# A change to a kernel

A Trainium2 kernel in Tile. Each change is traced through the code before it is run; then its result is given, and at the end why.

## The inputs

From the reference program:

~~~python
D_MODEL = 1024
BATCH = 1
SEQ = 512
DEPTH = 1
CTX_LEN = 256
GRID_W = 64
N_HEADS = 8
HEAD_DIM = 64
D_ATT = N_HEADS * HEAD_DIM
WIN_ROWS_MAX = 8
WIN_COLS = 16
D_CONV = 512
CONV_WIDTH = 31
N_GROUPS = 4
EXPERTS_PER_GROUP = 8
N_EXPERTS = N_GROUPS * EXPERTS_PER_GROUP
TOP_K_IN_GROUP = 2
D_EXPERT = 512
MOE_BLOCK = 128
NORM_EPS = 1e-6
NEG_INF = -1e30
Q0 = 0
K0 = Q0 + D_ATT
V0 = K0 + D_ATT
GLU0 = V0 + D_ATT
GA0 = GLU0 + 2 * D_CONV
GB0 = GA0 + D_MODEL
D_IN = GB0 + D_MODEL
CHUNK = 64
Q_BLOCK = 2 * CHUNK
N_FOX_HEADS = 8
N_SB_HEADS = 8
FOX_WIDTH = N_FOX_HEADS * HEAD_DIM
SB_WIDTH = N_SB_HEADS * HEAD_DIM
MIX_WIDTH = FOX_WIDTH + SB_WIDTH
IN_COLS = 3 * FOX_WIDTH + N_FOX_HEADS + 3 * SB_WIDTH
PEER_HEADS = 8
PEER_N_KEYS = 128
PEER_N_EXPERTS = PEER_N_KEYS * PEER_N_KEYS
PEER_TOPK = 16
PEER_D_KEY = 256
PEER_HALF = PEER_D_KEY // 2
PEER_TOKEN_BLOCK = 128
N_MOD = 6
EPS = 1e-6
_drawn_inputs = setup_inputs
def setup_inputs(seed=0):
    out = dict(first_inputs(seed))
    for name, value in second_inputs(seed + 1).items():
        if name != "x":
            out[name + "_2"] = value
    return out
def setup_inputs(seed=0):
    import zlib
    import numpy as np
    out = dict(_drawn_inputs(seed))
    spreads = {}
    factors = {'b_mod': 3.417,
     'norm_mix': 6.575,
     'rpb': 8.0,
     'conv_b': 7.935,
     'conv_ln_g': 7.16,
     'conv_ln_b': 8.0,
     'norm_ffn': 3.116,
     'b_router_group': 6.872,
     'b_router_expert': 8.0}
    for name, (base, spread) in spreads.items():
        noise = np.random.default_rng([zlib.crc32(name.encode()), seed]).standard_normal(out[name].shape)
        drawn = base * np.exp(spread * noise) if base else spread * noise
        out[name] = __import__('jax').numpy.asarray(drawn.astype(out[name].dtype))
    for name, factor in factors.items():
        out[name] = (out[name] * factor).astype(out[name].dtype)
    return out
~~~

## The kernel

This version passes the check below. Parts that the changes do not touch are left out, as marked.

~~~python
import itertools
from contextlib import ExitStack
import numpy as np
import concourse.bass as bass
import concourse.tile as tile
from concourse import mybir
from concourse.bass import ds
F32 = mybir.dt.float32
F32R = mybir.dt.float32r
BF = mybir.dt.bfloat16
I32 = mybir.dt.int32
U32 = mybir.dt.uint32
# ... lines 13 to 16 left out
T = 512
D = 1024
KD = 8
# ... lines 20 to 70 left out
class Loader:
    def __init__(self, nc):
# ... lines 73 to 76 left out
        self.next = 0
# ... lines 78 to 84 left out
    def pump(self):
        while self.next < len(self.units):
            key, ap, allowed = self.units[self.next]
# ... lines 88 to 100 left out
            self.next += 1
# ... lines 102 to 105 left out
    def free(self, key):
        self.live.pop(key)[1] = False
        for _, _, fifo in self.pools.values():
# ... lines 109 to 111 left out
class Splitter:
# ... lines 113 to 134 left out
    def pump(self, limit):
        while self.todo and len(self.ready) < limit:
            if self.todo[0] is None:
                return
            key, k, k0, k1, lo, hi, last = self.todo[0]
# ... lines 140 to 143 left out
            H, L = [self.pool.tile([128, k1 - k0, hi - lo], F32R, name=t, tag=t, bufs=self.ahead + 1) for t in self.tags]
            self.ready.append((key, H, L))
            self.kern.nc.scalar.copy(H, v)
            self.late.append((key, H, L, v, last))
            if not self.defer:
                self.lows()
    def lows(self):
        late, self.late = self.late, []
        for key, H, L, v, last in late:
            (self.kern.nc.vector if self.low == "v" else self.kern.nc.gpsimd).tensor_tensor(
                out=L, in0=v, in1=H, op=OP.subtract)
            if last:
# ... lines 156 to 165 left out
class Rms:
    def __init__(self, kern, ps, sm, x, n, nk=8, w=None, wide=1, square=True, slots=None, cstag="cssb",
                 tag="cs"):
        self.k, self.ps, self.sm, self.x, self.n, self.nk, self.wide = kern, ps, sm, x, n, nk, wide
        self.w = w or (lambda k: kern.one)
        self.square, self.slots, self.cstag = square, slots, cstag
        self.pt = ps.tile([128, n * 128], F32, name="cs", tag=tag, bufs=1)
# ... lines 173 to 188 left out
    def mm(self, k):
# ... lines 190 to 192 left out
        for k in self.pend:
            j = 32 * (k % 4)
            self.k.nc.tensor.matmul(self.pt[j:j + 32], self.w(k), self.q.pop(k), start=k < 4, stop=k >= self.nk - 4,
                                    skip_group_check=True)
# ... lines 197 to 202 left out
    def finish(self, sel="msel"):
        nc, n = self.k.nc, self.n
        sb = self.sm.tile([128, n * 128], F32, name="cssb", tag=self.cstag, bufs=1)
        nc.scalar.copy(sb, self.pt)
# ... lines 207 to 211 left out
class Fill:
# ... lines 213 to 216 left out
    def run(self, us):
        self.credit += us
        while self.credit > 0:
            c = next(self.g, None)
# ... lines 221 to 228 left out
class Kern:
# ... lines 230 to 240 left out
    def c(self, k):
        a, b = CST[k]
        return self.cst[:, a:b]
    def p(self, k):
        a, b = PRM[k]
        return self.prm[:, a:b]
    def evac(self, out, in_, eng=None):
# ... lines 248 to 252 left out
        else:
            self.nc.scalar.copy(out, in_)
    def split(self, H, L, x, low="v"):
        self.nc.scalar.copy(H, x)
        (self.nc.vector if low == "v" else self.nc.gpsimd).tensor_tensor(out=L, in0=x, in1=H, op=OP.subtract)
    def mm3(self, ps, a, b, start, stop, skip=False):
        te = self.nc.tensor
        te.matmul(ps, a[0], b[0], start=start, stop=False, skip_group_check=skip)
        te.matmul(ps, a[0], b[1], start=False, stop=False, skip_group_check=skip)
        te.matmul(ps, a[1], b[0], start=False, stop=stop, skip_group_check=skip)
    def rstd_ln(self, r, ss, scale, bias, val=None):
        V = self.nc.vector
# ... lines 265 to 272 left out
        V.tensor_tensor(out=t, in0=r, in1=r, op=OP.mult)
        V.tensor_tensor(out=t, in0=t, in1=y, op=OP.mult)
        V.scalar_tensor_tensor(r, t, 1.5, r, op0=OP.add, op1=OP.mult)
    def row_bcast(self, bc, r, n, width=1):
        g = 128 // width
        for j in range(n):
            for w in range(width):
                c = j * width + w
                self.nc.tensor.matmul(bc[w * g:(w + 1) * g, j * 128:(j + 1) * 128],
                                      r[:, c:c + 1].to_broadcast([128, g]), self.c("ident"), start=True, stop=True,
                                      skip_group_check=True)
    def rms_rows(self, sm, ss, n, name="rr", d=D):
# ... lines 285 to 287 left out
    def rms_pre(self, ps, sm, tag="bc", bufs=2):
# ... lines 289 to 293 left out
    def spread(self, ps, r, n, tag="bc", bufs=2):
# ... lines 295 to 297 left out
    def modulated(self, sm, x, bc, n, a, sh, H, L, hf=None, ks=range(KD), each=lambda k: None):
        nc = self.nc
        def low(k, t):
            if hf is None:
                nc.vector.scalar_tensor_tensor(L[:, k], t, sh[:, k:k + 1], H[:, k], op0=OP.add, op1=OP.subtract)
            elif H is not None:
                nc.vector.tensor_tensor(out=L[:, k], in0=hf[:, k], in1=H[:, k], op=OP.subtract)
        last = None
        for k in ks:
            t = sm.tile([128, n * 128], F32, name="mt", tag="sq", bufs=2)
            nc.vector.scalar_tensor_tensor(t, x[:, k], a[:, k:k + 1], bc, op0=OP.mult, op1=OP.mult)
            if last:
                low(*last)
            if hf is not None:
                nc.scalar.activation(hf[:, k], t, AF.Identity, bias=sh[:, k:k + 1])
                if H is not None:
                    nc.scalar.copy(H[:, k], hf[:, k])
# ... lines 315 to 317 left out
            last = (k, t)
        low(*last)
    def run(self):
        nc, tc, ap = self.nc, self.tc, self.ap
        with ExitStack() as es:
            cp = es.enter_context(tc.tile_pool(name="const", bufs=1))
# ... lines 324 to 327 left out
            self.cst = cp.tile([128, NCST], F32, name="cst")
            self.prm = cp.tile([128, NPRM], F32, name="prm")
# ... lines 330 to 336 left out
            self.eps = cp.tile([128, 1], F32, name="eps")
            nc.vector.memset(self.eps, EPS)
            self.eps2 = cp.tile([128, 1], F32, name="eps2")
            nc.vector.memset(self.eps2, EPS * EPS)
            self.pre = cp.tile([128, 4], F32, name="pre")
            self.newt = cp.tile([128, 8], F32, name="newt")
            self.pre2 = cp.tile([128, 4], F32, name="pre2")
            self.one = cp.tile([128, 32], F32, name="one")
            nc.vector.memset(self.one, 0.0)
            nc.vector.memset(self.one[:, 0:1], 1.0)
            self.mod1 = cp.tile([128, 48, 2], F32, name="mod1")
            self.mod2 = cp.tile([128, 48], F32, name="mod2")
# ... lines 349 to 354 stand in the diff
            order = ["b1", "moe", "att2", "peer"]
            i0 = order.index(self.start) if self.start else 0
            i1 = order.index(self.stop) if self.stop else len(order) - 1
            if self.start:
                self.debug_start()
            for s in order[i0:i1 + 1]:
                getattr(self, "do_" + s)()
                self.tap(s, self.xT) if s != "peer" else None
    def plan(self):
# ... lines 364 to 411 left out
        if "att2" in on:
            m2 = 8
            for u in range(12):
                ld.add(("in2", u), ap["w_in2"][u])
                (sp.add_cols if u % 6 < 4 else sp.add_rows)(("in2", u), 8, 2)
                for _ in range((0, 2, 2, 2, 2, 2, 3, 1, 1, 1, 0, 0)[u]):
# ... lines 418 to 448 left out
        for n in ("ao", "co", "wo"):
            for m in range(8):
                plan.append((n, m))
                if n == "wo":
                    plan.append(("m2", m))
        return plan
    def mod_start(self, pool):
        nc = self.nc
# ... lines 457 to 462 stand in the diff
        w = self.ld.get((which, u)).rearrange("p (k n) -> p k n", k=8)
        cs = self.cs1
        pt = ps.tile([128, 512], F32, name="pt", tag=tag, bufs=bufs)
        for k in range(8):
            j = k % 4
            nc.tensor.matmul(pt[32 * j:32 * j + 32, :256], cs[:, k, :], w[:, k, :], start=k < 4, stop=k >= 4,
                             skip_group_check=True)
        self.ld.free((which, u))
        self.mod_flush(ps, pt)
        sb = sm.tile([128, 256], F32, name="modsb", tag="modsb", bufs=2)
        nc.scalar.copy(sb, pt[:, :256])
        self.mod_pend = (which, u, sb)
    def mod_flush(self, ps, pt=None, tag="mod", bufs=1):
# ... lines 476 to 479 left out
        self.mod_pend = None
        if pt is None:
            pt = ps.tile([128, 512], F32, name="pt", tag=tag, bufs=bufs)
        pm = pt[:, 256:260].rearrange("p (a b) -> p a b", b=2)
        for h in range(2):
            nc.tensor.matmul(pm[:, h, :], sb[:, h * 128:(h + 1) * 128], self.c("msel"), start=True, stop=True)
        nc.scalar.copy(self.mod1[:, 2 * u:2 * u + 2, :], pm)
    def mod_row(self, pool, i, load=True):
# ... lines 488 to 493 stand in the diff
        w = self.ld.get((which, u)).rearrange("p (b n) -> p b n", b=2)
        for b in range(2):
            o = self.mod1[:, 2 * u + b, 0:1] if which == "m1" else self.mod2[:, 2 * u + b:2 * u + b + 1]
            self.nc.vector.scalar_tensor_tensor(w[:, b], w[:, b], 1.0, self.crow, op0=OP.mult,
                                                op1=OP.mult, accum_out=o)
        self.ld.free((which, u))
    def mod_bias(self, which, a, b):
        V = self.nc.vector
        o = slice(2 * a, 2 * b)
        if which == "m1":
            n = 2 if b <= 8 else 1
            V.tensor_tensor(out=self.mod1[:, o, :n], in0=self.mod1[:, o, :n],
                            in1=self.p("b_mod")[:, o].unsqueeze(2).to_broadcast([128, 2 * (b - a), n]), op=OP.add)
# ... lines 507 to 510 left out
    def debug_start(self):
        nc = self.nc
        with ExitStack() as es:
# ... lines 514 to 516 left out
            self.mod_row(sm, 0)
            nc.scalar.activation(self.crow, self.crow, AF.Silu)
# ... lines 519 to 524 left out
            nc.gpsimd.dma_start(out=self.crow, in_=ap["crow"][:, D:])
            nc.scalar.activation(self.crow, self.crow, AF.Silu)
# ... lines 527 to 533 left out
        if self.start in ("moe", "peer"):
            with self.tc.tile_pool(name="psd2", bufs=1, space=PSUM) as ps, self.tc.tile_pool(name="smd2", bufs=1) as sm:
                self.rstd_ln(self.pre, Rms(self, ps, sm, self.xT, 4).all()[:, :, 0], 1.0 / D, self.eps, EPS)
            self.have = True
    def do_b1(self):
        nc, tc, ap = self.nc, self.tc, self.ap
        V = nc.vector
        with ExitStack() as es:
            hp = es.enter_context(tc.tile_pool(name="h", bufs=1))
            sm = es.enter_context(tc.tile_pool(name="sm", bufs=1))
# ... lines 544 to 546 left out
            cv = es.enter_context(tc.tile_pool(name="cv", bufs=1))
# ... lines 548 to 552 left out
            with ExitStack() as e2:
# ... lines 554 to 556 left out
                with tc.tile_pool(name="ps1", bufs=1, space=PSUM) as ps, tc.tile_pool(name="w0", bufs=1) as w0:
                    self.mod_start(w0)
                    nc.scalar.preload_act_table_set("natural_log_exp_and_others")
                    self.mod_row(sm, 0, False)
# ... lines 561 to 572 left out
    def project1(self, hcp, extra, ps, sm, x, h, qT, kT, v):
# ... lines 574 to 583 left out
        pts = [ps.tile([128, T], F32, name="pt", tag="fl", bufs=4) for m in range(4)]
        def part(k, ms=range(4)):
            for m in ms:
                H, L = w[m]
# ... lines 588 to 639 left out
        def keys(w, m, lat):
            pt = ps.tile([128, T], F32, name="pt", tag="fl", bufs=4)[:, :T if lat else CTX]
# ... lines 642 to 644 left out
            nc.scalar.copy(kT[:, m - 4, 0 if lat else T:T if lat else T + CTX], pt)
        nc.scalar.activation(self.crow, self.crow, AF.Silu)
        nc.scalar.preload_act_table_set("natural_log_exp_and_others")
# ... lines 648 to 657 left out
        for n, _ in enumerate(self.value_steps(("in", 4), ps, h, v, hc, (("fl", 4, 1),))):
# ... lines 659 to 663 left out
    def load_bias(self, hd, n):
        nc = self.nc
        for i in range(hd, hd + n):
            nc.gpsimd.dma_start(out=self.bias[:, i % 4], in_=self.ap["rpbx"][i])
        for i in range(hd, hd + n):
            nc.gpsimd.tensor_tensor(out=self.bias[:, i % 4], in0=self.bias[:, i % 4],
                                    in1=self.c("band").unsqueeze(1).to_broadcast([128, 14, 64]), op=OP.add)
    def conv_steps(self, u_t, y):
        V = self.nc.vector
# ... lines 673 to 682 left out
    def value_steps(self, key, ps, h, v, hc=None, tags=(("fl", 2, 1),)):
        n = 6 if hc is not None else 4
        for u in range(2):
            k0 = (key[0], key[1] + u)
            w = [self.sp.get(k0), self.sp.get(k0, pump=False)]
            for j0 in range(0, n, 2):
                tg, nb, banks = tags[(n // 2 * u + j0 // 2) % len(tags)]
                pv = ps.tile([128, banks * 512], F32, name="pvv", tag=tg, bufs=nb)
                pv = pv[:, :512].rearrange("p (j n) -> p j n", j=2)
                for j in range(j0, j0 + 2):
                    s = h if j < 4 else hc
                    o = (j % 4) * 128
                    for k in range(8):
                        H, L = w[k // 4]
                        self.mm3(pv[:, j - j0], (s[0][:, k, o:o + 128], s[1][:, k, o:o + 128]),
# ... lines 698 to 700 left out
                self.evac(v[:, j0:j0 + 2, u * 256:(u + 1) * 256], pv)
    def dmaj_steps(self, key, h, ps, out, kn=8, tag="fl", pump=True):
        H, L = self.sp.get(key, pump)
        pt = ps.tile([128, T], F32, name="pt", tag=tag, bufs=2)
# ... lines 705 to 708 left out
    def dmaj(self, key, h, ps, kn=8):
        H, L = self.sp.get(key)
        pt = ps.tile([128, T], F32, name="pt", tag="mm", bufs=2)
# ... lines 712 to 714 left out
    def attention1(self, h, qT, kT, v, u_t, g_t, gA, conv, sm):
        nc, tc, ap = self.nc, self.tc, self.ap
        V = nc.vector
        with tc.tile_pool(name="a1", bufs=1) as a1, tc.tile_pool(name="ps2", bufs=1, space=PSUM) as ps:
            glus = []
            def glu(m):
                def out(pt):
                    nc.scalar.copy(u_t[:, m, 15:15 + T] if m < 4 else g_t[:, m - 4], pt)
                    glus.append(m)
                return self.dmaj_steps(("in", 6 + m // 2), h, ps, out)
            def glu_end(ms):
# ... lines 726 to 729 left out
                nc.scalar.preload_act_table_set("natural_log_exp_and_others")
            def gate(m):
                return self.dmaj_steps(("in", 10 + m // 2), h, ps, lambda pt: nc.scalar.copy(gA[:, m], pt))
            fill = Fill([glu(m) if m < 8 else gate(m - 8) for m in self.fill], 12 * 5.3)
            def products(hp, i):
                loc = [ps.tile([128, T], F32, name=f"loc{s}", tag=f"loc{s}") for s in range(2)]
                cxs = [ps.tile([128, CTX], F32, name=f"cxs{s}", tag=f"cxs{s}") for s in range(2)]
                for part in range(2):
                    for s in range(2):
                        r = slice(64 * s, 64 * s + 64)
                        nc.tensor.matmul((loc[s], cxs[s])[part], qT[r, hp, i * 128:(i + 1) * 128],
                                         kT[r, hp, (0, T)[part]:(T, T + CTX)[part]], start=True, stop=True,
                                         skip_group_check=True)
# ... lines 743 to 781 left out
                            nc.tensor.transpose(t1[:, c - c0], P[:, c * 128:(c + 1) * 128], self.c("ident"))
                        self.evac(PT[:, c0:c1], t1[:, :c1 - c0], "s")
                return PTs, t1[:, 3]
            def pv(hp, i, PTs, p):
                for c in range(6):
                    for s in range(2):
                        hd = 2 * hp + s
                        nc.tensor.matmul(p[64 * s:64 * s + 64], v[:, c, hd * 64:(hd + 1) * 64], PTs[s][:, c],
                                         start=c == 0, stop=c == 5, skip_group_check=True)
                self.evac(qT[:, hp, i * 128:(i + 1) * 128], p)
            seq = [(hp, i) for hp in range(4) for i in range(4)]
# ... lines 793 to 823 left out
        V = nc.vector
# ... lines 825 to 857 left out
    def merge(self, hp, cv, h, y, att, gA4, conv, sm):
        nc, tc, ap = self.nc, self.tc, self.ap
        V = nc.vector
        with tc.tile_pool(name="mg", bufs=1) as mg, tc.tile_pool(name="ps3", bufs=1, space=PSUM) as ps:
# ... lines 862 to 871 left out
            norm = self.layernorm(cv, ps, sm, y)
# ... lines 873 to 923 left out
    def do_moe(self):
        nc, tc, ap, ld = self.nc, self.tc, self.ap, self.ld
        x = self.xT
        with ExitStack() as es:
# ... lines 928 to 945 left out
            with tc.tile_pool(name="rt", bufs=1) as rp, tc.tile_pool(name="psr", bufs=1, space=PSUM) as ps:
                hf = rp.tile([128, KD, T], F32, name="hf")
# ... lines 948 to 954 left out
                            nc.tensor.transpose(t1[:, k], hf[:, 4 * c + k, j * 128:(j + 1) * 128], self.c("ident"))
# ... lines 956 to 968 left out
            with tc.tile_pool(name="mk", bufs=1) as wk, tc.tile_pool(name="psm", bufs=1, space=PSUM) as ps:
# ... lines 970 to 1009 left out
    def route(self, mp, rp, ps, hf, turn, slots0, slot, over, gate, blk):
        nc = self.nc
        V = nc.vector
# ... lines 1013 to 1029 left out
        V.tensor_tensor(out=g[:, :, 0:4], in0=lg[:, :, 0:4], in1=b[:, 0:4].unsqueeze(1).to_broadcast([128, 4, 4]),
                        op=OP.add)
        e = t([128, 4, 4, 8], "e")
        V.tensor_tensor(out=e.rearrange("p j g e -> p j (g e)"), in0=lg[:, :, 4:36],
                        in1=b[:, 4:36].unsqueeze(1).to_broadcast([128, 4, 32]), op=OP.add)
# ... lines 1035 to 1044 left out
        V.tensor_tensor(out=oh, in0=iota[:, 0:4].unsqueeze(1).to_broadcast([128, 4, 4]),
                        in1=gf.unsqueeze(2).to_broadcast([128, 4, 4]), op=OP.is_equal)
        V.tensor_tensor(out=e, in0=e, in1=oh.unsqueeze(3).to_broadcast([128, 4, 4, 8]), op=OP.mult)
        es = t([128, 4, 8], "es")
        V.tensor_reduce(out=es, in_=e.rearrange("p j g e -> p j e g"), axis=AX.X, op=OP.add)
# ... lines 1050 to 1057 left out
        V.scalar_tensor_tensor(ek, gf.unsqueeze(1).to_broadcast([128, 2, 4]), 8.0, ek, op0=OP.mult, op1=OP.add)
        ohk = t([128, 2, 4, 32], "ohk")
        V.tensor_tensor(out=ohk, in0=iota[:, 0:32].unsqueeze(1).unsqueeze(1).to_broadcast([128, 2, 4, 32]),
                        in1=ek.unsqueeze(3).to_broadcast([128, 2, 4, 32]), op=OP.is_equal)
        M = t([128, 4, 32], "M", BF)
        V.tensor_tensor(out=M, in0=ohk[:, 0], in1=ohk[:, 1], op=OP.add)
# ... lines 1064 to 1069 left out
        V.tensor_tensor(out=ex, in0=g[:, :, 0:4], in1=gm[:, :, 0:1].to_broadcast([128, 4, 4]), op=OP.subtract)
        d = t([128, 4], "d")
        V.tensor_tensor(out=d, in0=em[:, :, 1], in1=em[:, :, 0], op=OP.subtract)
# ... lines 1073 to 1078 left out
        V.tensor_tensor(out=tmp, in0=rk[:, 0:4].unsqueeze(1).to_broadcast([128, 2, 4, 32]), in1=ohk, op=OP.mult)
        V.tensor_reduce(out=rank, in_=tmp, axis=AX.X, op=OP.add)
# ... lines 1081 to 1084 left out
        V.tensor_scalar(hi, rank, float(CAP), 8192.0, op0=OP.is_ge, op1=OP.mult)
        V.scalar_tensor_tensor(s0, ek, float(CAP), rank, op0=OP.mult, op1=OP.add)
        V.tensor_tensor(out=s0, in0=s0, in1=hi, op=OP.add)
# ... lines 1088 to 1090 left out
        V.tensor_tensor(out=gt, in0=cnt.unsqueeze(2).to_broadcast([128, 32, n]),
                        in1=iota[:, 1:n + 1].unsqueeze(1).to_broadcast([128, 32, n]), op=OP.is_gt)
        nb = t([128, 32], "nb")
        V.tensor_reduce(out=nb, in_=gt, axis=AX.X, op=OP.add)
        pg = t([128, 4], "pg")
        V.tensor_reduce(out=pg, in_=ex, axis=AX.X, op=OP.add)
        end = t([128, 32], "end")
        V.tensor_tensor_scan(out=end, data0=self.c("ones")[:, 0:32], data1=nb, initial=0.0, op0=OP.mult, op1=OP.add)
# ... lines 1099 to 1101 left out
        V.tensor_tensor(out=be, in0=end.unsqueeze(1).to_broadcast([128, 16, 32]),
                        in1=iota[:, 0:16].unsqueeze(2).to_broadcast([128, 16, 32]), op=OP.is_le)
        beg = t([128, 32], "beg")
        V.tensor_tensor(out=beg, in0=end, in1=nb, op=OP.subtract)
        bf = t([128, 17], "bf")
        V.tensor_reduce(out=bf[:, 1:17], in_=be, axis=AX.X, op=OP.add)
        V.tensor_tensor(out=tmp, in0=ohk, in1=beg.unsqueeze(1).unsqueeze(1).to_broadcast([128, 2, 4, 32]), op=OP.mult)
        V.tensor_scalar(bf[:, 1:17], bf[:, 1:17], 31.0, None, op0=OP.min)
        V.tensor_scalar(bf[:, 0:1], end[:, 31:32], -1.0, 0.0, op0=OP.add, op1=OP.max)
        V.tensor_reduce(out=over, in_=tmp, axis=AX.X, op=OP.add)
        V.tensor_copy(blk, bf[0:1, :])
        V.reciprocal(gate[:, 0], gate[:, 0])
        V.scalar_tensor_tensor(over, over, float(CAP), rank, op0=OP.mult, op1=OP.add)
        V.tensor_scalar(hi, hi, -8192.0 - CAP, None, op0=OP.add)
        V.tensor_tensor(out=gate[:, 0], in0=gate[:, 0], in1=pg, op=OP.mult)
        V.tensor_tensor(out=over, in0=over, in1=hi, op=OP.add)
        V.tensor_tensor(out=gate[:, 1], in0=gate[:, 0], in1=d, op=OP.mult)
# ... lines 1119 to 1128 left out
    def dispatch(self, ps, hH, hL, P, n, xg, bufs=2):
        nc = self.nc
        g = 512 // n if n >= 128 else 4
        def product(pt, k, j, i, first):
            nc.tensor.matmul(pt, (hH, hL)[i][:, j, k * 128:(k + 1) * 128], P[:, j, :n], start=first and i == 0,
                             stop=j == 3 and i == 1, skip_group_check=True)
# ... lines 1135 to 1140 left out
        for k0 in range(0, KD, g):
# ... lines 1142 to 1152 left out
            nc.scalar.copy(xg[:, k0:k0 + g], pt)
    def turned(self, wk, PT, srow, grow, pcol):
        V = self.nc.vector
# ... lines 1156 to 1160 left out
        V.tensor_tensor(out=gs[:, 2:3], in0=gs[:, 0:1], in1=gs[:, 1:2], op=OP.add)
# ... lines 1162 to 1164 left out
    def swiglu(self, wk, G, U, n=512):
        nc = self.nc
        sg = wk.tile([128, 512], F32, name="sg", tag="sg", bufs=self.two)
        nc.scalar.activation(sg[:, :n], G[:, :n], AF.Silu)
# ... lines 1169 to 1174 left out
    def pair_products(self, pr, xg):
        nc, ld = self.nc, self.ld
        gu = [self.pg.tile([128, 512], F32, name="gu", tag="gu", bufs=2) for m in range(2)]
        for u in range(2):
            for m in range(2):
                w = [ld.get(("gu", pr, u, m, s)).rearrange("p (k n) -> p k n", k=4) for s in range(2)]
                for k in range(4):
                    for s in range(2):
                        o = pr % 2 * 128 + s * 64
                        nc.tensor.matmul(gu[m][64 * s:64 * s + 64], xg[:, 4 * u + k, o:o + 64], w[s][:, k],
                                         start=u == 0 and k == 0, stop=u == 1 and k == 3, skip_group_check=True)
# ... lines 1186 to 1190 left out
    def inner(self, wk, ps, a):
        nc = self.nc
        tp = ps.tile([128, 4, 128], F32, name="tp", tag="pd", bufs=2)
        for f in range(4):
            nc.tensor.transpose(tp[:, f], a[:, f * 128:(f + 1) * 128], self.c("ident"))
        aT = wk.tile([128, 4, 128], F32, name="aT", tag="aT", bufs=self.two)
        nc.scalar.copy(aT, tp)
        return aT
    def pair_down(self, wk, ps, pr, aT, gs, yH, yL, hs=range(2), lo=0, hi=512):
        nc, ld = self.nc, self.ld
        for h in hs:
            w = [ld.get(("dn", pr, h, s)).rearrange("p (k n) -> p k n", k=4) for s in range(2)]
            Y = ps.tile([128, 512], F32, name="Y", tag="Y", bufs=2)[:, :hi - lo]
            for k in range(4):
                for s in range(2):
                    nc.tensor.matmul(Y[64 * s:64 * s + 64], aT[:, k, 64 * s:64 * s + 64], w[s][:, k, lo:hi],
                                     start=k == 0, stop=k == 3, skip_group_check=True)
# ... lines 1208 to 1212 left out
    def last_pairs(self, wk, ps, pr, xg, a, gs, turned, yH, yL, PT):
# ... lines 1214 to 1217 left out
        self.nc.scalar.preload_act_table_set("natural_log_exp_and_others")
# ... lines 1219 to 1237 left out
    def combine(self, ps, y, rms=None, n=1, ds=range(KD)):
# ... lines 1239 to 1257 left out
    def overflow(self, wk, ps, orow, grow, xg, PT, yH, yL, get, free, side=True):
        nc = self.nc
        V = nc.vector
        gs = self.turned(wk, PT, orow, grow, self.c("pmod"))
        gu = []
        for name in ("w_eg", "w_eu"):
            pt = (self.pg if side else ps).tile([128, 512], F32, name="gu", tag="gu", bufs=2)
            gu.append(pt)
            for u in range(2):
                w = get(name, u).rearrange("p (k n) -> p k n", k=4)
                for k in range(4):
                    for s in range(2):
                        nc.tensor.matmul(pt[64 * s:64 * s + 64, :256], xg[:, 4 * u + k], w[:, k, s * 256:(s + 1) * 256],
                                         start=u == 0 and k == 0, stop=u == 1 and k == 3, skip_group_check=True)
# ... lines 1272 to 1274 left out
        for f in range(2):
            nc.tensor.transpose(tp[:, f], a[:, f * 128:(f + 1) * 128], self.c("ident"))
        aT = wk.tile([128, 4, 128], F32, name="aT", tag="aT", bufs=self.two)[:, :2]
        nc.scalar.copy(aT, tp)
        Y = ps.tile([128, 512], F32, name="Y", tag="Y", bufs=2)
        for hs in ((0, 1),) if side else ((0,), (1,)):
            w = {h: get("w_ed", h).rearrange("p (k n) -> p k n", k=4) for h in hs}
            for s in range(2):
                for k in range(2):
                    for h in hs:
                        nc.tensor.matmul(Y[64 * h:64 * h + 64], aT[:, k, 64 * s:64 * s + 64], w[h][:, 2 * s + k],
                                         start=s == 0 and k == 0, stop=s == 1 and k == 1, skip_group_check=True)
# ... lines 1287 to 1295 left out
    def overflow_rest(self, mp, hH, hL, over, gate, blk):
# ... lines 1297 to 1302 left out
        with tc.tile_pool(name="ov", bufs=1) as wk, tc.tile_pool(name="pso", bufs=1, space=PSUM) as ps:
# ... lines 1304 to 1324 left out
        V = self.nc.vector
# ... lines 1326 to 1329 left out
        V.tensor_tensor(out=og[:, :, 1], in0=g, in1=g, op=OP.mult)
# ... lines 1331 to 1345 left out
    def do_att2(self):
        nc, tc = self.nc, self.tc
        x = self.xT
        V = nc.vector
        if not self.have:
            nc.scalar.preload_act_table_set("natural_log_exp_and_others")
        self.mul_cols(self.amul, self.p("g_mix2"), self.mod2[:, 8:16])
        V.tensor_tensor(out=self.amul, in0=self.amul, in1=self.p("final_norm"), op=OP.mult)
        with ExitStack() as es:
            hp = es.enter_context(tc.tile_pool(name="h2", bufs=1))
# ... lines 1356 to 1362 left out
            sq, sk, sv, fq = [qkv.tile([128, 4, T], F32, name=n) for n in ("sq", "sk", "sv", "fq")]
            with ExitStack() as e2:
                fx = e2.enter_context(tc.tile_pool(name="fx", bufs=1))
                fk, fv = [fx.tile([128, 4, T], F32, name=n) for n in ("fk", "fv")]
                Fb = fx.tile([128, 8, T], F32, name="Fb")
                with tc.tile_pool(name="ps4", bufs=1, space=PSUM) as ps:
                    self.sp.low = "g"
                    self.sp.pump(3)
# ... lines 1371 to 1383 stand in the diff
                                nc.scalar.mul(fq[:, m], pt, 0.125)
                            else:
                                nc.scalar.copy(fk[:, m - 4], pt)
                        if m == 0:
                            for _ in itertools.zip_longest(*(
                                    self.dmaj_steps(("in2", 0), h, ps,
                                                    lambda pt, m=m: nc.scalar.mul(fq[:, m], pt, 0.125), pump=m == 0)
                                    for m in range(2))):
                                pass
                        elif m > 1:
                            for _ in self.dmaj_steps(("in2", m // 2), h, ps, out):
                                pass
                        next(decay, None)
# ... lines 1397 to 1399 left out
                    for n, _ in enumerate(self.value_steps(("in2", 4), ps, h, fv)):
                        next(decay, None)
                        if n % 8 == 4:
                            self.mod_rows("m2", 15 + n // 8)
                    for _ in decay:
                        pass
                with tc.tile_pool(name="ps5", bufs=1, space=PSUM) as ps:
                    self.fox(fx, ps, sm, h, fq, fk, fv, Fb, sq, sk)
            with tc.tile_pool(name="sb", bufs=1) as sb, tc.tile_pool(name="ps6", bufs=1, space=PSUM) as ps:
# ... lines 1409 to 1411 left out
    def decays(self, ps, sm, h, Fb):
        nc = self.nc
        V = nc.vector
        wf = self.p("w_f").rearrange("p (k n) -> p k n", k=8)
        wH = sm.tile([128, 8, 8], F32R, name="wfH")
        wL = sm.tile([128, 8, 8], F32R, name="wfL")
        nb = sm.tile([8, 1], F32, name="nb")
        self.split(wH, wL, wf)
        V.tensor_scalar(nb, self.p("b_fg")[:8], -1.0, None, op0=OP.mult)
        yield
        p = ps.tile([128, T], F32, name="fp", tag="st", bufs=1)
        for k in range(KD):
            self.mm3(p[:8], (wH[:, k], wL[:, k]), (h[0][:, k], h[1][:, k]), k == 0, k == KD - 1)
        z = sm.tile([128, T], F32, name="fz", tag="sq", bufs=2)[:8]
        nc.scalar.activation(z, p[:8], AF.Identity, scale=-1.0, bias=nb)
        e = sm.tile([128, T], F32, name="fe", tag="sq", bufs=2)[:8]
        V.scalar_tensor_tensor(e, z, -1.0, z, op0=OP.mult, op1=OP.min)
        nc.scalar.activation(e, e, AF.Exp)
        nc.scalar.activation(e, e, AF.Ln, bias=1.0)
        V.scalar_tensor_tensor(z, z, 0.0, e, op0=OP.max, op1=OP.add)
        F = sm.tile([128, T], F32, name="F", tag="cssb", bufs=1)[:8]
        V.tensor_tensor_scan(out=F, data0=self.c("ones")[:8, 0:1].to_broadcast([8, T]), data1=z, initial=0.0,
                             op0=OP.mult, op1=OP.add)
        F3 = sm.tile([128, 2 * T], BF, name="F3", tag="sq", bufs=2)[:72, :T]
        sel = sm.tile([72, 8], BF, name="fsel")
        nc.gpsimd.memset(F3, 0.0)
        nc.gpsimd.memset(sel, 0.0)
        for i in range(3):
            o = slice(32 * i, 32 * i + 8)
            nc.scalar.copy(sel[o], self.c("ident")[o, o])
        yield
        b = sm.tile([128, 2, T], BF, name="fpart", tag="sq", bufs=2)[:8]
        for i in range(3):
            part = F3[:8] if i == 0 else b[:, i - 1]
            nc.scalar.copy(part, F)
            if i < 2:
                V.tensor_tensor(out=F, in0=F, in1=part, op=OP.subtract)
            if i:
                nc.scalar.copy(F3[32 * i:32 * i + 8], part)
        yield
# ... lines 1452 to 1458 stand in the diff
        V = nc.vector
        sq = sm.tile([128, T], F32, name="sq", tag="sq", bufs=2)
        nc.scalar.activation(sq, pv, AF.Square)
        V.tensor_copy(fo, pv)
        yield
        st = ps.tile([128, T], F32, name="st", tag="st", bufs=1)
        for j in range(4):
            nc.tensor.matmul(st[:, 2 * j:2 * j + 2], sq[:, j * 128:(j + 1) * 128], self.c("hsel"),
# ... lines 1467 to 1476 left out
        V.scalar_tensor_tensor(out, fo, g, st, op0=OP.mult, op1=OP.mult)
        yield
    def fox(self, fx, ps, sm, h, fq, fk, fv, Fb, sq, sk):
        nc = self.nc
        V = nc.vector
        negu = fx.tile([128, 128], BF, name="negu")
        V.tensor_copy(negu, self.c("negu"))
        def proj(m):
            if m < 4:
                return self.dmaj_steps(("in2", 6 + m // 2), h, ps, lambda pt: nc.scalar.mul(sq[:, m], pt, 0.125))
            return self.dmaj_steps(("in2", 6 + m // 2), h, ps, lambda pt: nc.scalar.copy(sk[:, m - 4], pt))
        fill = Fill([proj(m) for m in range(8)], 8 * 8 * 0.66)
        ssum = fx.tile([128, 4, 4, 2], F32, name="ssum")
        def scores(hp, i):
            n = 128 * (i + 1)
            S = [ps.tile([128, T], F32, name=f"S{s}", tag=f"S{s}") for s in range(2)]
            for s in range(2):
                nc.tensor.matmul(S[s][:, i * 128:n], self.idb, negu, start=True, stop=False, skip_group_check=True)
            for s in range(2):
                nc.tensor.matmul(S[s][:, :n], fq[64 * s:64 * s + 64, hp, i * 128:n], fk[64 * s:64 * s + 64, hp, :n],
                                 start=False, stop=True, skip_group_check=True)
            res = []
            for s in range(2):
                P = fx.tile([128, T], F32, name="P", tag="P", bufs=2)
                m = fx.tile([128, 1], F32, name="m", tag="m", bufs=4)
                V.tensor_tensor_reduce(out=P[:, :n], in0=S[s][:, :n], in1=Fb[:, 2 * hp + s, :n], scale=-1.0,
# ... lines 1503 to 1506 left out
        def turn(hp, i, Ps):
            PTs = []
            for P in Ps:
                t1 = ps.tile([128, 4, 128], F32, name="t1", tag="tr", bufs=2)
                for c in range(i + 1):
                    nc.tensor.transpose(t1[:, c], P[:, c * 128:(c + 1) * 128], self.c("ident"))
# ... lines 1513 to 1517 left out
        def pv(hp, i, PTs):
            if i == 0:
                pvs[hp] = ps.tile([128, T], F32, name="pv", tag="pv")
            p = pvs[hp]
            for c in range(i + 1):
                for s in range(2):
                    hd = 2 * hp + s
                    nc.tensor.matmul(p[64 * s:64 * s + 64, i * 128:(i + 1) * 128], fv[:, c, hd * 64:(hd + 1) * 64],
                                     PTs[s][:, c], start=c == 0, stop=c == i, skip_group_check=True)
        norm = iter(())
        pend = None
        for n, (hp, i) in enumerate((hp, i) for hp in range(4) for i in range(4)):
            Ps = scores(hp, i)
            if pend:
                pv(*pend)
                if pend[1] == 3:
                    q = pend[0]
                    norm = self.head_norm(ps, sm, pvs[q], fq[:, q], self.p("g_fox"), fq[:, q],
                                          ssum[:, q].rearrange("p i s -> p (i s)"))
                    next(norm)
            fill.run(fill.left / (21 - n))
            next(norm, None)
# ... lines 1540 to 1545 left out
        pv(*pend)
        norm = self.head_norm(ps, sm, pvs[3], fq[:, 3], self.p("g_fox"), fq[:, 3],
                              ssum[:, 3].rearrange("p i s -> p (i s)"))
        for share in (0.3, 0.5):
            next(norm)
            fill.run(share * left)
        fill.finish()
        for _ in norm:
            pass
    def stick(self, hp, sb, ps, sm, h, q, k, v, fox):
        nc = self.nc
        V = nc.vector
# ... lines 1558 to 1569 left out
        def scores(u):
# ... lines 1571 to 1573 left out
            for j, o, qb, w in units[b]:
                for s in range(2):
                    r = slice(64 * s, 64 * s + 64)
                    nc.tensor.matmul(z[:, s, o:o + w], k[r, hp, j * 128:(j + 1) * 128], q[r, hp, qb * 128:qb * 128 + w],
                                     start=o == 0, stop=False, skip_group_check=True)
            for s in range(2):
                for o in diag[b]:
                    nc.tensor.matmul(z[:, s, o:o + 128], self.idb, negl, start=False, stop=True, skip_group_check=True)
            sp = sb.tile([128, 2, 512], F32, name="sp", tag="sp", bufs=4)
            H = sb.tile([128, 2, 512], F32R, name="H", tag="H", bufs=3)
            L = sb.tile([128, 2, 512], F32R, name="L", tag="L", bufs=3)
# ... lines 1585 to 1594 left out
        def rest(u):
# ... lines 1596 to 1598 left out
            for s in range(2):
                for x in (H, L):
                    nc.tensor.matmul(z[:, s, :n], ltri, x[:, s, :n], start=False, stop=False, skip_group_check=True)
                    for i, o, m in later[u[1]]:
                        nc.tensor.matmul(z[:, s, o:o + 128 * m].rearrange("p (m q) -> p m q", m=m), nones,
                                         x[:, s, i:i + 128].unsqueeze(1).to_broadcast([128, m, 128]), start=False,
                                         stop=x is L and m == 1, skip_group_check=True)
# ... lines 1606 to 1608 left out
        def pv(u):
            hp, b = u
            a = A.pop(u)
            if b == 0:
                pvs[hp] = ps.tile([128, T], F32, name="pv", tag="pv")
            for n, (j, o, qb, w) in enumerate(reversed(units[b])):
                for s in range(2):
                    hd = 2 * hp + s
                    nc.tensor.matmul(pvs[hp][64 * s:64 * s + 64, qb * 128:qb * 128 + w], v[:, j, hd * 64:(hd + 1) * 64],
                                     a[:, s, o:o + w], start=n == 0, stop=n == len(units[b]) - 1,
                                     skip_group_check=True)
        def norm(hp):
            fo = sm.tile([128, T], F32, name="fo", tag="cssb", bufs=1)
            for _ in self.head_norm(ps, sm, pvs[hp], fo, self.p("g_sb"), fo):
                yield
            self.split(mH[:, 4 + hp], mL[:, 4 + hp], fo)
        seq = [(hp, b) for hp in range(4) for b in (0, 2, 3)]
        nrm = iter(())
        scores(seq[0])
        scores(seq[1])
        for _ in self.value_steps(("in2", 10), ps, h, v, None, (("z", 3, 2), ("pv", 1, 1))):
            pass
        mH = hp.tile([128, KD, T], F32R, name="mH", tag="hH")
        mL = hp.tile([128, KD, T], F32R, name="mL", tag="hL")
        pts, w = {}, {}
        def part(m, ks):
            if m not in pts:
                pts[m] = ps.tile([128, 2, 512], F32, name="z", tag="z", bufs=3)[:, 0]
            if m not in w:
                w[m] = self.sp.get(("out2", m // 2), m > 2)
            H, L = w[m]
# ... lines 1640 to 1659 stand in the diff
                    nrm = norm(u[0])
                    next(nrm)
        part(1, range(6))
        part(2, ())
        self.sp.pool, self.sp.tags, self.sp.low = sb, ("H", "L"), "g"
        self.sp.pump(1)
        next(nrm)
        part(0, (6,))
        part(1, (6,))
        part(2, range(3))
        next(nrm)
        self.sp.pump(2)
        part(2, range(3, 7))
        for _ in nrm:
            pass
        x = self.xT
        rms = Rms(self, ps, sm, x, 4, slots=[t[:, m] for t in (q, k) for m in range(4)], tag="pv")
# ... lines 1677 to 1686 left out
    def peer_plan(self):
        seq = []
        c = 0
        for m in range(16):
            seq.append(("q", m))
            if m >= 2:
                for _ in range({14: 4, 15: 19}.get(m, 2)):
                    seq.append(("d", c))
                    c += 1
        seq.append(("mark",))
        while c < SPILL:
            seq.append(("d", c))
            c += 1
        seq.append(("sums",))
        seq.append(("d", SPILL))
        for c in range(SPILL, 128):
            if c < 127:
                seq.append(("d", c + 1))
            seq.append(("u", c))
        for c in range(SPILL):
            seq.append(("u", c))
        return seq
    def do_peer(self):
        nc, tc, ap = self.nc, self.tc, self.ap
        x = self.xT
        V = nc.vector
        ND = 384
        JG = 3
        seq = self.peer_plan()
        self.mul_cols(self.amul, self.p("g_ffn2"), self.mod2[:, 32:40])
        with ExitStack() as es:
# ... lines 1718 to 1729 left out
            def score_steps(c, ps, pool, out):
                H, L = self.sp.get(("d", c // 2))
# ... lines 1732 to 1740 left out
            def score(c, ps, pool):
                r = []
                for _ in score_steps(c, ps, pool, r.append):
                    pass
# ... lines 1745 to 1747 left out
            def spill(c, ps, pool):
                for _ in spill_steps(c, ps, pool):
                    pass
            with ExitStack() as e2:
                rt = e2.enter_context(tc.tile_pool(name="rt2", bufs=1))
                i1, i2, gt = [rt.tile([128, 4, 128], F32, name=n) for n in ("i1", "i2", "gt")]
                with ExitStack() as e3:
# ... lines 1755 to 1759 left out
                    V.tensor_copy(idr, self.c("ident"))
# ... lines 1761 to 1765 left out
                    def x_turn(i):
                        t1 = xt[i] = ps.tile([128, 4, 128], F32, name="t1", tag=("s4", "xt")[i // 2 % 2], bufs=2)
                        for k in range(4):
                            nc.tensor.transpose(t1[:, k], x[:, i % 2 * 4 + k, i // 2 * 128:(i // 2 + 1) * 128],
                                                self.c("ident"))
                    def x_store(i):
                        r = sm.tile([128, 4, 128], F32, name="xr", tag="sc", bufs=6)
                        nc.scalar.copy(r, xt.pop(i))
# ... lines 1774 to 1791 left out
                    def flush():
                        while pend:
# ... lines 1794 to 1798 left out
                            nc.scalar.copy(sc, s4)
# ... lines 1800 to 1802 left out
                    def query(m, pt):
                        flush()
                        q = sm.tile([128, T], F32, name="q", tag="q", bufs=2)
                        nc.scalar.copy(q, pt)
                        return m, q
                    while True:
                        s = seq.pop(0)
# ... lines 1810 to 1820 left out
                        if m == 0:
                            two = []
                            for k, _ in enumerate(itertools.zip_longest(*(
# ... lines 1824 to 1831 left out
                            seq.pop(0)
# ... lines 1833 to 1841 left out
                    for j in range(3):
                        t1 = ps.tile([128, 4, 128], F32, name="t1", tag="s4", bufs=2)
                        for i, a in enumerate((i1, i2, gt)):
                            nc.tensor.transpose(t1[:, i], a[:, j], self.c("ident"))
                        for i in range(3):
                            nc.scalar.copy(cl[:, i, j * 128:(j + 1) * 128], t1[:, i])
            self.sp.ahead, self.sp.low = 2, "v"
            self.sp.use(es.enter_context(tc.tile_pool(name="w4", bufs=1)))
            with ExitStack() as e3:
# ... lines 1851 to 1853 left out
                while seq[0][0] != "sums":
                    first.append(seq.pop(0)[1])
                seq.pop(0)
# ... lines 1857 to 1866 left out
                def more():
                    nonlocal done
                    next(steps, None)
                    done += 1
                def onehots(tok):
                    oo = gp.tile([128, 2, 4, 128], F32, name="oo", tag="oo", bufs=2)
                    V.tensor_tensor(out=oo, in0=iota.unsqueeze(1).unsqueeze(1).to_broadcast([128, 2, 4, 128]),
                                    in1=cl[:, 0:2, tok:tok + 4].unsqueeze(3).to_broadcast([128, 2, 4, 128]),
# ... lines 1875 to 1882 left out
                for j in range(6):
                    stg = gp.tile([128, 128, 64], F32, name="stg", tag="stg", bufs=2)
                    for b in range(16):
# ... lines 1886 to 1893 left out
                        nc.scalar.copy(stg[:, :, 4 * b:4 * b + 4], pg.rearrange("p t i -> p i t"))
# ... lines 1895 to 1902 left out
                for f in put:
                    f()
                    for _ in range(KEEP):
                        more()
                for _ in steps:
                    pass
                self.sp.defer = False
                self.sp.lows()
            with ExitStack() as e3:
# ... lines 1912 to 1916 left out
                order = [s[1] for s in seq if s[0] == "u"]
# ... lines 1918 to 1923 left out
                def result(j, tmp, src, add, hfs=(0, 1)):
                    o = [slice(hf * 512, (hf + 1) * 512) for hf in range(2)]
                    for hf in hfs:
                        V.tensor_tensor(out=tmp[:, 0, o[hf]], in0=src[hf], in1=g2[:, o[hf]], op=OP.mult)
                    for hf in hfs:
                        add.tensor_tensor(out=xr[:, j, o[hf]], in0=tmp[:, 0, o[hf]], in1=xr[:, j, o[hf]], op=OP.add)
                    def squares():
                        for hf in hfs:
                            nc.scalar.activation(tmp[:, 1, o[hf]], xr[:, j, o[hf]], AF.Square,
                                                 accum_out=ss[:, j, hf:hf + 1])
# ... lines 1934 to 1986 left out
                last, end = [], []
                for n, c in enumerate(order):
# ... lines 1989 to 2005 left out
                    H, L = self.sp.get(("u", c // 2), n < 126)
# ... lines 2007 to 2033 left out
                    last = []
# ... lines 2035 to 2072 left out
        V = self.k.nc.vector
# ... lines 2074 to 2119 left out
        V = self.k.nc.vector
# ... lines 2121 to 2148 left out
        V = self.k.nc.vector
# ... lines 2150 to 2152 left out
        V.tensor_tensor(out=self.cand, in0=self.hv[:, :, 0].unsqueeze(3).to_broadcast([128, 4, 16, 16]),
                        in1=self.hv[:, :, 1].unsqueeze(2).to_broadcast([128, 4, 16, 16]), op=OP.add)
# ... lines 2155 to 2159 left out
        V = self.k.nc.vector
# ... lines 2161 to 2177 left out
        V = nc.vector
        g = self.gt.rearrange("p j (h k) -> p (j h) k", h=8)
        tv = self.tv.rearrange("p j h k -> p (j h) k")
        V.tensor_tensor(out=g, in0=tv, in1=tv[:, :, 0:1].to_broadcast([128, 32, 16]), op=OP.subtract)
        nc.scalar.activation(self.gt, self.gt, AF.Exp)
        s = self.t([128, 32], "gsum")
        V.tensor_reduce(out=s, in_=g, axis=AX.X, op=OP.add)
        V.reciprocal(s, s)
        V.tensor_tensor(out=g, in0=g, in1=s.unsqueeze(2).to_broadcast([128, 32, 16]), op=OP.mult)
# ... lines 2187 to 2278 left out
~~~

## The check

Each version is built for the chip and then run in the instruction-level simulator with its race detector on. The run must end, and the outputs must be finite and agree with the reference within bounds. A version can fail by a data race, a semaphore race, a deadlock, NaN or inf, wrong values, a read of memory that it has not written, or a refusal by the build. The simulator fills memory that was never written with NaN and refuses most reads of bytes that still belong to an earlier tile. Tile gives a tile its slot at its first write; tiles of one tag take their slots in the order in which the code first writes them, while other ready work may be reordered; a deadlock over slots is found when the kernel is built.

## Change 1, to the kernel above

~~~diff
--- before.py
+++ after.py
@@ -349,6 +349,7 @@
             self.amul = cp.tile([128, 8], F32, name="amul")
             self.amulc = cp.tile([128, 8], F32, name="amulc")
             self.idb = cp.tile([128, 128], BF, name="idb")
+            self.cs2 = cp.tile([128, 8], F32, name="cs2")
             self.plan()
             ld.pump()
             nc.sync.dma_start(out=self.prm[:, nr:], in_=ap["prm"][:, nr:])
@@ -457,6 +458,7 @@
         self.cs1 = pool.tile([128, 8, 32], F32, name="cs1")
         nc.vector.memset(self.cs1, 0.0)
         nc.scalar.activation(self.cs1[:, :, 0:2], self.p("cc").rearrange("p (k c) -> p k c", c=2), AF.Silu)
+        nc.scalar.activation(self.cs2, self.p("c2"), AF.Silu)
         nc.gpsimd.tensor_copy(self.idb, self.c("ident"))
     def mod_unit(self, which, u, ps, sm, tag="mod", bufs=1):
         nc = self.nc
@@ -488,6 +490,12 @@
         self.crow = pool.tile([128, D], F32, name="crow")
         if load:
             self.mod_load(i)
+    def mod_turn(self, ps, tag, bufs, hf, col):
+        pt = ps.tile([128, T], F32, name="crt", tag=tag, bufs=bufs)
+        for k in range(4):
+            self.nc.tensor.matmul(pt[:, k * 128:(k + 1) * 128], col(4 * hf + k).to_broadcast([128, 128]), self.c("ident"),
+                                  start=True, stop=True, skip_group_check=True)
+        self.nc.scalar.copy(self.crow[:, hf * 512:(hf + 1) * 512], pt)
     def mod_load(self, i):
         self.nc.gpsimd.dma_start(out=self.crow, in_=self.ap["crow"][:, i * D:(i + 1) * D])
     def mod_rows(self, which, u):
@@ -1371,13 +1379,14 @@
                     self.sp.low = "v"
                     both = self.norm_twice(ps, sm)
                     first = self.spread(ps, self.pre, 4)
-                    self.mod_row(sm, 1)
+                    self.mod_row(sm, 1, False)
+                    for hf in range(2):
+                        self.mod_turn(ps, "fl", 2, hf, lambda k: self.cs2[:, k:k + 1])
+                    decay = self.decays(ps, sm, h, Fb)
+                    next(decay)
                     self.modulated(sm, x, both, 4, self.amul, self.mod2[:, 0:8], hH, hL)
-                    nc.scalar.activation(self.crow, self.crow, AF.Silu)
-                    nc.scalar.preload_act_table_set("natural_log_exp_and_others")
                     wait = [lambda k=k: V.scalar_tensor_tensor(x[:, k], x[:, k], self.p("final_norm")[:, k:k + 1],
                                                                first, op0=OP.mult, op1=OP.mult) for k in range(KD)]
-                    decay = self.decays(ps, sm, h, Fb)
                     for m in range(8):
                         def out(pt):
                             if m < 4:
@@ -1452,7 +1461,7 @@
         for hd in range(8):
             p = ps.tile([128, T], F32, name="fb", tag="bc", bufs=2)
             nc.tensor.matmul(p, sel[:, hd:hd + 1].to_broadcast([72, 128]), F3, start=True, stop=True)
-            V.tensor_copy(Fb[:, hd], p)
+            nc.scalar.copy(Fb[:, hd], p)
             yield
     def head_norm(self, ps, sm, pv, fo, g, out, ssum=None):
         nc = self.nc
@@ -1640,20 +1649,26 @@
             for i in ks:
                 self.mm3(pts[m], (H[:, i], L[:, i]), (mH[:, i], mL[:, i]), i == 0, i == KD - 1)
         for n in range(13):
-            if 4 <= n < 8:
-                self.split(mH[:, n - 4], mL[:, n - 4], fox[:, n - 4])
+            last = 0 < n < 12 and seq[n - 1][1] == 3
             if n < 12:
                 rest(seq[n])
+            if last:
+                pv(seq[n - 1])
+                nrm = norm(seq[n - 1][0])
+                next(nrm)
             if n + 2 < 12:
                 scores(seq[n + 2])
-            next(nrm, None)
+            if not last:
+                next(nrm, None)
+            if n < 4:
+                self.split(mH[:, n], mL[:, n], fox[:, n])
             if n == 10:
                 self.sp.pump(3)
             if n == 12:
                 for _ in nrm:
                     pass
                 part(0, range(6))
-            if n > 0:
+            if n > 0 and not last:
                 u = seq[n - 1]
                 pv(u)
                 if u[1] == 3:
~~~

### Trace

1. The hunks, in order.
- Hunk 1: new const tile `cs2`, [128, 8] F32, 32 bytes per partition.
- Hunk 2: `mod_start` writes `cs2` by a Silu of `self.p("c2")` on ScalarE.
- Hunk 3: new `mod_turn`, with a PSUM tile [128, 512] F32 of a given tag, four matmuls and a copy into half of `crow`.
- Hunk 4: `do_att2` uses `mod_row(sm, 1, False)` and two `mod_turn` calls on "fl" (2 buffers); `decay` is created and stepped once before `modulated`; the Silu of `crow` and the table preload go.
- Hunk 5: the evacuation of `fb` into `Fb` moves from VectorE to ScalarE.
- Hunk 6: the 13-trip loop of `stick`: `pv` and the start of `norm` move ahead of `scores` when the previous unit ends a head pair, `next(nrm, None)` becomes conditional, and the fox splits move to trips 0..3.

2. Hunks 1 and 2. Who writes `cs2` before its first read? `nc.scalar.activation(self.cs2, self.p("c2"), AF.Silu)` in `mod_start`, called in `do_b1`. Its source is `prm`, which is loaded by DMA before any stage; Tile orders the DMA and the read. The `PRM` table with the "c2" entry and the host layout are left out, so neither can be confirmed here. The 32 bytes of growth are negligible.

3. Hunk 3, values. A matmul gives lhsT.T @ rhs. With lhsT = `cs2[:, k:k+1]` broadcast to 128 columns and rhs the identity, out[m, n] = cs2[n, k]. So `crow[m, 128k + n]` = cs2[n, k] on every partition. For hf = 0, k runs 0..3 into columns 0..511; for hf = 1, `col(4..7)` fills columns 512..1023. All 1024 columns are written. Four groups with `start=True` share one bank: the Trainium skill's PSUM page says that such a start clears written-bits and not data, and each group is a single matmul, so nothing accumulates across them. The output is 512 fp32, one bank. The ScalarE copy reads PSUM and writes SBUF, which is legal. Operand forms match `row_bcast`, fp32 on both sides.

4. Hunk 4, slots. Is "fl" with 2 buffers consistent in `ps4`? `dmaj_steps` allocates [128, T] F32 with `tag=tag, bufs=2` and `value_steps` defaults to `("fl", 2, 1)`. Same size and count. The two `crt` tiles are written first and released by their copies, which depend only on PE and `cs2`. No cycle. `crow` now gets its first write from these copies, and the later `scalar_tensor_tensor` in `mod_row`'s companion `mod_rows` reads them under Tile's tracking.

5. Hunk 4, the removed activation. Is Silu still applied to the second conditioning vector? It is, once, in `cs2`. The removed preload concerns the table set only; the Trainium skill's ScalarE page says that the compiler back end places a load before every activation that needs one. Closed.

6. Hunk 4, the earlier `decay`. Up to its first `yield` the generator writes only `wfH`, `wfL` and `nb` from `prm`; it reads no `h`. The second step reads `h[0][:, k]`, and comes at the `next(decay, None)` of m = 0, after `modulated`. `h` was already a name usable there, as nothing between the old and new place of the call defines it. "sq" tiles in `sm` are taken after those of `modulated`: `z`, `e`, `F3`, `b`. `F3` can follow `e` after its last read, `b` can follow `z` after the scan. The generator is still drained by `for _ in decay`. How the closures in `wait` are called is left out; they read `first`, which keeps one "bc" slot until the last of them, but the slot of `both` is free after `modulated` and the `fb` tiles can take turns in it, so the "bc" slots form no visible cycle.

7. Hunk 5: `nc.scalar.copy(Fb[:, hd], p)`, PSUM fp32 to SBUF fp32. Legal and the same values.

8. Hunk 6, by hand. `seq` has 12 units, (hp, b) with b in (0, 2, 3). `last` holds when `seq[n - 1][1] == 3` and n < 12, so at n = 3, 6 and 9. At n = 12 it is false.
- n = 3: rest(seq[3]), pv((0,3)), `nrm = norm(0)`, first `next`; scores(seq[5]); the `next(nrm, None)` is skipped; split of fox 3.
- n = 4: `next(nrm, None)`, the second for norm(0); pv((1,0)) at the end.
- n = 5: third for norm(0).
- n = 6: `last`; pv((1,3)), then `nrm = norm(seq[5][0])` = norm(1) replaces norm(0) with no further step.
So norm(0) gets three steps. In the old order it was created at the end of trip 3 and stepped there, then at 4, 5 and 6: four.

9. Question: do three steps finish `norm`? Its last statement, `self.split(mH[:, 4 + hp], mL[:, 4 + hp], fo)`, runs only when `head_norm` is exhausted, so it needs one step more than `head_norm` has yields. Lines 1467 to 1476 of `head_norm` are left out, but the count follows from printed calls. For norm(3), `next(nrm)` is called in trip 12, again after `self.sp.pump(1)`, and again after `part(2, range(3))`, all three without a default. The third would raise StopIteration if there were fewer than three yields. So there are at least three, and the split comes at the fourth step or later. The passing code gave norm(0) exactly four steps, so the count is three yields.

10. The others. norm(1): n = 6, 7, 8, then replaced at n = 9: three steps, split not reached. norm(2): n = 9, 10, 11, then `next(nrm, None)` at n = 12 as `last` is false: four, and `for _ in nrm` drains besides. norm(3) is drained at the end. Therefore the splits into `mH[:, 4]`, `mL[:, 4]`, `mH[:, 5]` and `mL[:, 5]` are never emitted; dropping the suspended generator does not run them.

11. Does anything else write those columns? `mH` and `mL` are fresh tiles, `tag="hH"` and `"hL"`. The fox split now covers n = 0..3, columns 0..3. Norms 2 and 3 write columns 6 and 7. Columns 4 and 5 have no writer among the printed lines. They are read at n = 12 by `part(0, range(6))`, through `self.mm3(pts[m], (H[:, i], L[:, i]), (mH[:, i], mL[:, i]), ...)` with i = 4 and 5. Their slots by tag are those of the earlier `hH` and `hL`, so the bytes belong to an earlier tile.

12. Remaining places of hunk 6. The moved fox splits write `mH` after `value_steps(("in2", 10), ...)` has read `h`, so the slot can pass over. The earlier `pv` needs `A` of seq[n - 1], which the printed order of `rest` gives one trip before. The "pv" slot is read by the first step of `norm` before the next head pair's `pv` at n = 4. No further fault is seen.

13. Weighing. The new code in hunks 1 to 5 holds on the printed lines, with the unseen "c2" entry as the only open point. The lost fourth step of norm(0) and norm(1) is certain on every schedule: two of eight column blocks of `mH` and `mL` are read with no write, over an older tile's bytes. The forecast is a refused read of unwritten or foreign memory, ahead of NaN or wrong values in an output.

Verdict before the run: it reads memory that it has not written, or goes out of bounds (chance of passing: 3 in 100).

### Result

The version read memory that it had not written, or went out of bounds.

~~~text
RuntimeError: Attempt to read data for sbuf tensor mH_9034 (id: 959) accessed memory that's potentially conflicting with
  - hH_7231 (line 1368, 
~~~

## Trying a fix

Steps 9 to 11 found it: `norm(0)` and `norm(1)` lose their fourth step. The message names the read of `mH_9034` (id 959); 1368 belongs to `hH_7231`, the older tile on those bytes, and the text is cut there. A repair must finish each norm before replacing it.

~~~diff
--- before.py
+++ after.py
@@ -1655,4 +1655,6 @@
             if last:
                 pv(seq[n - 1])
+                for _ in nrm:
+                    pass
                 nrm = norm(seq[n - 1][0])
                 next(nrm)
~~~

At n = 6 and n = 9 the drain runs the missing split into columns 4 and 5, before the next norm takes the single `cssb` buffer for its `fo`. At n = 3 the iterator is empty. No tile is added. The simulation already got as far as the read of `mH`, so the build had found no slot deadlock in that version. The layout of `c2`, in a left-out table, could still give wrong values later; that risk seems small. Chance of passing: 89 in 100.

The patched version passed the check.

The run confirms that the drain closes the fault, as far as the simulator shows; the patched version was not run on a chip. The patch cures it: `for _ in nrm:` emits the one step left of `norm(0)` at n = 6 and of `norm(1)` at n = 9, so no extra order comes in and no part of the change is given up. Each hunk passed only together with the others, so none is proven alone.

## Why change 1 failed

A tile holds nothing of its own until it is written, whether or not an older tile had its bytes: every part of it that a matmul reads, as here, must be written first. The rule comes from the check, the conflict on `mH` from the message, and the missing writes from the code.

Before the change, `next(nrm, None)` stood in each trip ahead of the place where `nrm` was replaced, so the last statement of `norm` was always emitted. A chip would multiply the stale bytes in blocks 4 and 5 and give wrong results (not run).

The trace in hindsight. Steps 8 to 11 decided it. The three-yield count in step 9 rests on printed `next` calls plus the passing kernel's four steps, though part of `head_norm` is left out. Step 12 leans on left-out lines: the call of `rest` one trip before is printed, but that `rest` fills `A` is an assumption. The doubts about the "c2" entry in step 2 and the slots in steps 4 and 6 are settled for the simulator by the patched version, which keeps those hunks.

To carry over. When a change moves or skips `next` calls on a generator that a later assignment replaces, count the steps each instance gets against its yields plus one, and check what the steps that it no longer gets would have written.
